# A change to a kernel

A Trainium2 kernel in Tile for eight cores. Each change is traced through the code before it is run; then its result is given, and at the end why.

## The inputs

From the reference program:

~~~python
D_MODEL = 1024
BATCH = 1
SEQ = 256
DEPTH = 2
GRID_W = 64
CTX_LEN = 256
HEAD_DIM = 64
ATTN_WIDTH = D_MODEL // 2
N_HEADS = ATTN_WIDTH // HEAD_DIM
N_KV_HEADS = N_HEADS // 4
GQA_GROUP = N_HEADS // N_KV_HEADS
KV_WIDTH = N_KV_HEADS * HEAD_DIM
ROPE_PAIRS = HEAD_DIM // 4
ROPE_THETA = 10000.0
Q_BLOCK = 128
ATTN_SCALE = HEAD_DIM ** -0.5
LRU_WIDTH = D_MODEL // 4
LRU_BLOCKS = 4
LRU_BLOCK = LRU_WIDTH // LRU_BLOCKS
LRU_CONV_W = 4
LRU_PAD = (2, 1)
LRU_C = 8.0
SC_WIDTH = D_MODEL // 4
SC_CONV_W = 3
SC_PAD = (1, 1)
MIX_WIDTH = ATTN_WIDTH + LRU_WIDTH + SC_WIDTH
IN_WIDTH = ATTN_WIDTH + 2 * KV_WIDTH + 2 * LRU_WIDTH + 3 * SC_WIDTH
D_FF = (8 * D_MODEL // 3 + 127) // 128 * 128
N_MOD = 9
EPS = 1e-6
kernel_name = 'hymba_style_diffusion_hybrid_block'
~~~

The reference program's inputs, by name, type and shape, before any split over the cores:

~~~text
x: bfloat16 [1, 256, 1024]
c: bfloat16 [1, 1024]
ctx: bfloat16 [1, 256, 1024]
c_ctx: bfloat16 [1024]
w_mod: bfloat16 [2, 1024, 9216]
b_mod: bfloat16 [2, 9216]
norm_g: bfloat16 [2, 3, 1024]
w_ffn_in: bfloat16 [2, 2, 1024, 5632]
w_ffn_out: bfloat16 [2, 2, 2816, 1024]
w_in: bfloat16 [2, 1024, 2048]
q_norm_g: bfloat16 [2, 64]
k_norm_g: bfloat16 [2, 64]
lru_conv_w: bfloat16 [2, 4, 256]
lru_conv_b: bfloat16 [2, 256]
lru_wa: bfloat16 [2, 2, 4, 64, 64]
lru_ba: bfloat16 [2, 2, 256]
lru_wx: bfloat16 [2, 2, 4, 64, 64]
lru_bx: bfloat16 [2, 2, 256]
lru_lambda: bfloat16 [2, 2, 256]
sc_conv_w: bfloat16 [2, 3, 256]
sc_conv_b: bfloat16 [2, 256]
grp_norm_g: bfloat16 [2, 1024]
w_out: bfloat16 [2, 1024, 1024]
final_norm_g: bfloat16 [1024]
~~~

## The kernel

This version passes the check below. Parts that the changes do not touch are left out, as marked.

~~~python
import math
import ml_dtypes
import numpy as np
from concourse import mybir
import concourse.bass as bass
from concourse.kernels.custom_comms.mesh import tile_mesh_einops_device
AF = mybir.ActivationFunctionType
OP = mybir.AluOpType
AX = mybir.AxisListType
BF = mybir.dt.bfloat16
F32 = mybir.dt.float32
F16 = mybir.dt.float16
# ... lines 13 to 15 left out
N = 256
HN = 128
DFF = 352
CH = ((0, 128), (128, 128), (256, 96))
TW = 131
MAGIC = 1597463007.0
# ... lines 22 to 53 left out
def kernel(tc, ins, outs):
    nc = tc.nc
    out = outs[0]
    ins = {k: v[tuple([slice(None)] * len(v.shape))] for k, v in ins.items()}
    pid = nc.partition_id()
    kvh = pid // 4
    odd = pid % 2
    oth32 = (pid // 2) * 64 + (1 - odd) * 32
# ... lines 62 to 68 stand in the diff
    I32 = mybir.dt.int32
    with tc.sbuf_pool(name="w", bufs=1) as wp, tc.sbuf_pool(name="c", bufs=1) as cp, \
# ... lines 71 to 78 stand in the diff
        other = bass.ds(oth32, 32)
        PA = cp.tile([40, 128], BF, name="PA")
        d(out=PA[0:8], in_=ins["c_ctx"].rearrange("(k p) -> k p", p=128))
# ... lines 82 to 119 stand in the diff
            v = ins["w_in"][l].rearrange("(k p) n -> p k n", p=128)
            cols = [(0, 64, pid * 64), (64, 64, kvh * 64 + 512), (128, 32, pid * 32 + 768), (160, 32, oth32 + 768),
# ... lines 122 to 178 stand in the diff
        load_win(1, 1)
        load_wout(1, 1)
        idf = fc[:, 0:128]
        permf = fc[:, 128:256]
        blkf = fc[:, 256:384]
        cosf = fc[:, 384:640]
        sinf = fc[:, 640:896]
        idb = bc[:, 0:128]
        cbm = bc[0:64, 128:256]
        gsel = bc[:, 256:260]
        oneb = bc[:, 260:261]
        idh = cp.tile([128, 128], F16, name="idh")
        id0 = cp.tile([128, 128], F32, name="id0")
        eps = cp.tile([128, 1], F32, name="eps")
# ... lines 193 to 198 stand in the diff
        def small(shape, dt=F32):
            return pS_.tile(shape, dt, name="s")
        def rsqrt(src, n, scale, tag):
# ... lines 202 to 213 stand in the diff
            for t in range(2):
                mm(ps[:, t * 128:(t + 1) * 128], y[:, t:t + 1].to_broadcast([128, 128]), id0[:], start=True, stop=True)
            rb = rbt[h][rbi[h] % 2]
            rbi[h] += 1
            act(rb[:, 0:N], ps[:], AF.Copy)
            return rb
# ... lines 220 to 226 stand in the diff
            return ps
        def mod_ag(ps, nt, tag):
            sb = sp.tile([128, nt * 2], F32, name=f"ms{tag}")
            V.tensor_copy(sb[:], ps[:, 0:nt, :].rearrange("p t v -> p (t v)"))
# ... lines 231 to 253 stand in the diff
            sq = sp.tile([128, N], BF, name=f"sq{h}")
            act(sq[:], xr[h][:], AF.Square)
            V.tensor_scalar(S[:, 0:HN].bitcast(F16), xr[h][:], gcol, None, OP.mult)
            if sh is None:
# ... lines 258 to 264 stand in the diff
            V.tensor_copy(S[:, HN + 1:TW], ps[:])
# ... lines 266 to 298 stand in the diff
                if j not in bank:
                    bank[j] = pO.tile([128, 2, N], F32, name="o")
                for q in range(2):
# ... lines 302 to 327 stand in the diff
            x2 = sp.tile([128, N], F32, name=f"xr{h}", bufs=2)
            V.scalar_tensor_tensor(x2[:], ps[:], gate[l][:, n, h:h + 1], xr[h][:], OP.mult, OP.add)
# ... lines 330 to 337 stand in the diff
            sd = cp.tile([128, 3, 32], BF, name=f"sd{l}")
            for j in range(3):
                V.tensor_scalar(sd[64:96, j, :], idb[64:96, 64:96], P[64:96, 8 + j:9 + j], None, OP.mult)
            pg = cp.tile([128, 128], F32, name=f"pg{l}")
            V.tensor_scalar(pg[:], permf, P[:, 0:1], None, OP.mult)
            cg = cp.tile([128, N], F32, name=f"cosg{l}")
# ... lines 344 to 358 stand in the diff
            act(t1[:, 2:3], t1[:, 1:2], AF.Exp, scale=-1.0)
            act(t1[:, 3:4], t1[:, 2:3], AF.Ln, bias=1.0)
            s8 = cp.tile([64, 2], F32, name=f"s8{l}")
# ... lines 362 to 373 stand in the diff
                ps = pa.tile([128, 258], F32, name="a")
                for k in range(8):
                    mm(ps[:], WM[:, k, i * 128:(i + 1) * 128], rhs(T, k), start=(k == 0), stop=(k == 7))
# ... lines 377 to 397 stand in the diff
            mm(pn[:], blkf, sq[:], start=True, stop=True)
            pgt = pO.tile([128, N], F32, name="o")
            mm(pgt[:], gw[l][64:128, :], uc[64:128], start=True, stop=True)
            rq = sp.tile([128, N], F32, name="rq")
            act(rq[:], pn[:], AF.Ln, bias=eps[:])
            act(rq[:], rq[:], AF.Exp, scale=-0.5)
            tg = sp.tile([128, N], F32, name="tg")
            act(tg[:], pgt[:], AF.Relu, bias=gb[:])
            act(tg[:], tg[:], AF.Exp, scale=-1.0, bias=cl[:])
# ... lines 407 to 413 stand in the diff
                if full:
                    V.tensor_scalar(qT[:], zn[0:64], P[0:64, 0:1], None, OP.mult)
                V.tensor_scalar(ksl, zn[64:128], P[64:128, 0:1], None, OP.mult)
            else:
                pp = small([128, N])
                mm(pp[:], pg[:], zn[:], start=True, stop=True)
                t1 = sp.tile([128, N], F32, name="rt1")
# ... lines 421 to 443 left out
            if full:
                pSs = []
                for t in range(2):
                    pS = pa.tile([128, 512], F32, name="a")
                    mm(pS[:, 0:nk * 128], qT[:, t * 128:(t + 1) * 128], kT[:, 0:nk * 128], start=True, stop=True)
                    pSs.append(pS)
                for t in range(2):
                    st = sp.tile([128, 4], F32, name="smx", bufs=2)
                    V.tensor_reduce(st[:, 0:1], pSs[t][:, 0:nk * 128], AX.X, OP.max)
                    V.tensor_scalar(st[:, 1:2], st[:, 0:1], -0.125, None, OP.mult)
                    pr = sp.tile([128, 512], F16, name="prob", bufs=2)
                    act(pr[:, 0:nk * 128], pSs[t][:, 0:nk * 128], AF.Exp, scale=0.125, bias=st[:, 1:2], accum_out=st[:, 2:3])
# ... lines 456 to 462 stand in the diff
            hf = sp.tile([32, N], F32, name="hf", bufs=2)
            hb = sp.tile([32, N], F32, name="hb", bufs=2)
            i0 = 0.0 if h == 0 else hst[l][0][:, N - 1:N]
            i1 = 0.0 if h == 0 else hst[l][1][:, 0:1]
            V.tensor_tensor_scan(hf[:], aa[0:32], xi[0:32], i0, OP.mult, OP.add)
            dgs = []
            for t in range(2 if full else 0):
                V.reciprocal(sts[t][:, 3:4], sts[t][:, 2:3])
                dg = sp.tile([128, 128], F16, name="dg", bufs=2)
                V.tensor_scalar(dg[:], idh[:], sts[t][:, 3:4], None, OP.mult)
                dgs.append(dg)
            V.tensor_tensor_scan(hb[:, ::-1], aa[32:64, ::-1], xi[32:64, ::-1], i1, OP.mult, OP.add)
# ... lines 475 to 480 stand in the diff
                for kt in range(nk):
                    mm(pT[:, kt, :], prs[t][:, kt * 128:(kt + 1) * 128], dgs[t][:], start=True, stop=True)
                pTs.append(pT)
            PTs = []
            for t in range(2):
                PT = sp.tile([128, 4, 128], F16, name="PT", bufs=2)
                if t == 0:
                    act(PT[:, 0:nk], pTs[t][:, 0:nk], AF.Copy)
                else:
                    V.tensor_copy(PT[:, 0:nk], pTs[t][:, 0:nk])
                PTs.append(PT)
            po = pO.tile([64, N], F32, name="o")
# ... lines 493 to 499 stand in the diff
            zg = Z[96:128]
            act(G, zg, AF.Square)
            k0 = 2.0 * math.sqrt(2.0 / math.pi)
            V.tensor_scalar(G, G, 0.044715 * k0, k0, OP.mult, OP.add)
            V.tensor_tensor(G, G, zg, OP.mult)
            act(G, G, AF.Relu, bias=cl[96:128])
            act(G, G, AF.Exp, scale=-1.0, bias=cl[96:128])
# ... lines 507 to 519 left out
            act(sqm[:], raw[:], AF.Square)
            M = sp.tile([128, HN + 8], F32, name=f"M{h}")
            V.tensor_scalar(M[:, 0:HN].bitcast(F16), raw[:], P[:, 12:13], None, OP.mult)
            ps = small([128, 2, 4])
            for t in range(2):
                mm(ps[:, t, :], sqm[:, t * 128:(t + 1) * 128], gsel, start=True, stop=True)
            V.tensor_copy(M[:, HN:HN + 8], ps[:].rearrange("p t g -> p (t g)"))
# ... lines 527 to 535 stand in the diff
            y = rsqrt(ss[:], 8, 1.0, "m")
            se = sp.tile([128, 2, 128], F32, name="sse")
            V.tensor_copy(se[:].rearrange("p t (g c) -> p (t g) c", g=4), y[:].unsqueeze(2).broadcast_to([128, 8, 32]))
            ps = small([128, N])
            for t in range(2):
# ... lines 541 to 547 stand in the diff
                V.tensor_tensor(mn[:, 2 * q:2 * q + 2], MT[:, 2 * q:2 * q + 2, 0:HN].bitcast(F16),
                                rm[:].unsqueeze(1).broadcast_to([128, 2, N]), OP.mult)
            for r in range(8):
                mm(po[:], wmo[l][:, r, :], mn[:, r], start=(r == 0), stop=(r == 7))
            x2 = sp.tile([128, N], F32, name=f"xr{h}", bufs=2)
# ... lines 553 to 656 stand in the diff
            rc = rsqrt(rs[:], 2, 1.0 / 1024, 1)
            for t in range(2):
                ps = pa.tile([128, 8, 128], F16, name="a")
                for r in range(8):
                    nc.tensor.transpose(ps[:, r, :], T[:, r, t * 64:(t + 1) * 64].bitcast(F16), idh[:])
                ob = sp.tile([128, 8, 128], BF, name="ob", bufs=2)
                V.tensor_scalar(ob[:, 0:4], ps[:, 0:4], rc[:, t:t + 1], None, OP.mult)
                act(ob[:, 4:8], ps[:, 4:8], AF.Copy, scale=rc[:, t:t + 1])
                nc.sync.dma_start(out=out[0, t * 128:(t + 1) * 128, :], in_=ob[:].rearrange("p r d -> p (r d)"))
~~~

## The check

Each version is built for the chip and then run in the instruction-level simulator with its race detector on. The run must end, and the outputs must be finite and agree with the reference within bounds. A version can fail by a data race, a semaphore race, a deadlock, NaN or inf, wrong values, a read of memory that it has not written, or a refusal by the build. The simulator fills memory that was never written with NaN and refuses most reads of bytes that still belong to an earlier tile. Tile gives a tile its slot at its first write; tiles of one tag take their slots in the order in which the code first writes them, while other ready work may be reordered; a deadlock over slots is found when the kernel is built.

## Change 1, to the kernel above

~~~diff
--- before.py
+++ after.py
@@ -62,7 +62,13 @@
     f32c, bfc = _consts()
     f32d = nc.inline_tensor(f32c, name="f32c")
     bfd = nc.inline_tensor(bfc.astype(ml_dtypes.bfloat16), name="bfc")
-    act = nc.scalar.activation
+    table = [None]
+    def act(out, in_, func, **kw):
+        need = {AF.Exp: "natural_log_exp_and_others", AF.Ln: "natural_log_exp_and_others", AF.Silu: "silu_and_others"}.get(func)
+        if need and need != table[0]:
+            nc.scalar.preload_act_table_set(need)
+            table[0] = need
+        return nc.scalar.activation(out, in_, func, **kw)
     V = nc.vector
     mm = nc.tensor.matmul
     ET = mybir.EngineType
@@ -71,8 +77,8 @@
             tc.sbuf_pool(name="s", bufs=1) as sp, \
             tc.psum_pool(name="pa", bufs=3) as pa, tc.psum_pool(name="po", bufs=3) as pO, \
             tc.psum_pool(name="ps", bufs=2) as pS_:
-        silu_set = lambda: nc.scalar.preload_act_table_set("silu_and_others")
-        exp_set = lambda: nc.scalar.preload_act_table_set("natural_log_exp_and_others")
+        nc.scalar.preload_act_table_set("silu_and_others")
+        table[0] = "silu_and_others"
         d = nc.scalar.dma_start
         e = nc.sync.dma_start
         own = bass.ds(pid * 32, 32)
@@ -82,38 +88,54 @@
         d(out=PA[8:16], in_=ins["c"][0].rearrange("(k p) -> k p", p=128))
         bc = cp.tile([128, 264], BF, name="bc")
         d(out=bc[:], in_=bfd[:])
-        d(out=PA[16:24], in_=ins["norm_g"][0, 0].rearrange("(k p) -> k p", p=128))
-        d(out=PA[24:40], in_=ins["b_mod"][0, 0:2048].rearrange("(k p) -> k p", p=128))
-        wmA = wp.tile([128, 8, 256], BF, name="wmA")
-        e(out=wmA[:], in_=ins["w_mod"][0].rearrange("(k p) n -> p k n", p=128)[:, :, bass.ds(pid * 256, 256)])
+        e(out=PA[16:24], in_=ins["norm_g"][0, 0].rearrange("(k p) -> k p", p=128))
+        e(out=PA[24:40], in_=ins["b_mod"][0, 0:2048].rearrange("(k p) -> k p", p=128))
+        wmA = wp.tile([128, 8, 256], BF, name="wm256")
+        wmv = [ins["w_mod"][l].rearrange("(k p) n -> p k n", p=128) for l in range(2)]
+        e(out=wmA[:], in_=wmv[0][:, :, bass.ds(pid * 256, 256)])
         xin = [cp.tile([128, 2, 1024], BF, name=f"xin{h}") for h in range(2)]
-        for h, nm in ((0, "ctx"), (1, "x")):
-            e(out=xin[h][:], in_=ins[nm][0].rearrange("(a p) n -> p a n", p=128))
-        win, wout, wmx, wmo = {}, {}, {}, {}
-        paced = []
-        def wload(out, in_, free=False):
-            i = e(out=out, in_=in_)
-            if not free:
-                if len(paced) >= 2:
-                    tc.add_manual_dep(i.ins, paced[-2].ins.name,
+        xsrc = [ins[nm][0].rearrange("(a p) n -> p a n", p=128) for nm in ("ctx", "x")]
+        e(out=xin[0][:], in_=xsrc[0])
+        win, wout, wmx, wmo, wmd = {}, {}, {}, {}, {}
+        queue = []
+        last = [None]
+        credit = [0.0]
+        def later(cost, out, in_):
+            queue.append((cost, out, in_))
+        def pump(us):
+            credit[0] += us
+            while queue and credit[0] > 0:
+                cost, o, i_ = queue.pop(0)
+                credit[0] -= cost
+                i = e(out=o, in_=i_)
+                if last[0] is not None:
+                    tc.add_manual_dep(i.ins, last[0].ins.name,
                                       mybir.DependencyInfo(mybir.DependencyClass.Sync, mybir.DependencyReason.DATA),
                                       reason="pace")
-                paced.append(i)
-        def load_win(l, f, free=False):
+            if not queue:
+                credit[0] = 0.0
+        def load_win(l, f):
             a = wp.tile([128, 8, 704], BF, name="win", bufs=2)
             v = ins["w_ffn_in"][l, f].rearrange("(k p) n -> p k n", p=128)
             for q in range(4):
                 ks = slice(q * 2, q * 2 + 2)
                 for g in range(2):
-                    wload(a[:, ks, g * DFF:(g + 1) * DFF], v[:, ks, bass.ds(pid * DFF + 2816 * g, DFF)], free)
+                    later(0.55, a[:, ks, g * DFF:(g + 1) * DFF], v[:, ks, bass.ds(pid * DFF + 2816 * g, DFF)])
             win[l, f] = a
-        def load_wout(l, f, free=False):
+        def load_wout(l, f):
             b = wp.tile([128, 3, 1024], BF, name="wou", bufs=2)
             o = ins["w_ffn_out"][l, f]
-            wload(b[:, 0, :], o[0:128], free)
-            wload(b[:, 1, :], o[128:256], free)
-            wload(b[0:96, 2, :], o[256:352], free)
+            later(0.75, b[:, 0, :], o[0:128])
+            later(0.75, b[:, 1, :], o[128:256])
+            later(0.6, b[0:96, 2, :], o[256:352])
             wout[l, f] = b
+        def load_mod(l, m0, m1, bufs):
+            n = (m1 - m0) * 128
+            t = wp.tile([128, 8, n], BF, name=f"wm{n}", bufs=bufs)
+            step = 4 if n < 700 else 2
+            for q in range(0, 8, step):
+                later(0.36 * n * step / 512, t[:, q:q + step, :], wmv[l][:, q:q + step, bass.ds(1024 * m0 + pid * n, n)])
+            wmd[l, m0] = t
         def load_mix(l):
             a = wp.tile([128, 8, 384], BF, name=f"wmx{l}")
             b = wp.tile([128, 8, 128], BF, name=f"wmo{l}")
@@ -122,57 +144,58 @@
                     (192, 32, pid * 32 + 1536), (224, 32, pid * 32 + 1280),
                     (256, 64, kvh * 64 + 640), (320, 32, pid * 32 + 1792), (352, 32, pid * 32 + 1024)]
             for o, n, s in cols:
-                wload(a[:, :, o:o + n], v[:, :, bass.ds(s, n)])
+                later(0.5 if n == 32 else 0.75, a[:, :, o:o + n], v[:, :, bass.ds(s, n)])
             w = ins["w_out"][l]
-            wload(b[0:64], w[0:512].rearrange("(r p) n -> p r n", p=64))
-            wload(b[64:96], w[512:768].rearrange("(r p) n -> p r n", p=32))
-            wload(b[96:128], w[768:1024].rearrange("(r p) n -> p r n", p=32))
+            later(0.75, b[0:64], w[0:512].rearrange("(r p) n -> p r n", p=64))
+            later(0.4, b[64:96], w[512:768].rearrange("(r p) n -> p r n", p=32))
+            later(0.4, b[96:128], w[768:1024].rearrange("(r p) n -> p r n", p=32))
             wmx[l], wmo[l] = a, b
-        load_win(0, 0, True)
         PR = cp.tile([26, 2, 128], BF, name="PR")
         V.memset(PR[:], 0.0)
+        PM = cp.tile([13, 2, 128], BF, name="PM")
+        V.memset(PM[:], 0.0)
         do = bass.ds(pid * 128, 128)
-        e(out=PR[13:22], in_=ins["b_mod"].rearrange("l (m e) -> m l e", m=9)[:, :, do])
-        e(out=PR[22:25], in_=ins["norm_g"].rearrange("l n e -> n l e")[:, :, do])
-        e(out=PR[25:26, 0], in_=ins["final_norm_g"].unsqueeze(0)[:, do])
-        load_wout(0, 0, True)
-        wmB = wp.tile([128, 8, 1152], BF, name="wmB")
-        v = ins["w_mod"][0].rearrange("(k p) n -> p k n", p=128)
-        for q in range(4):
-            ks = slice(q * 2, q * 2 + 2)
-            wload(wmB[:, ks, 0:896], v[:, ks, bass.ds(2048 + pid * 896, 896)], True)
         fc = cp.tile([128, 896], F32, name="fc")
-        e(out=fc[:], in_=f32d[:])
-        e(out=PR[0:1, :, 0:64], in_=ins["q_norm_g"].unsqueeze(0))
-        e(out=PR[0:1, :, 64:128], in_=ins["k_norm_g"].unsqueeze(0))
-        e(out=PR[1:5, :, 0:32], in_=ins["lru_conv_w"].rearrange("l j c -> j l c")[:, :, own])
-        e(out=PR[1:5, :, 32:64], in_=ins["lru_conv_w"].rearrange("l j c -> j l c")[:, :, other])
-        for o in (0, 32, 64):
-            e(out=PR[5:6, :, o:o + 32], in_=ins["lru_conv_b"].unsqueeze(0)[:, :, own])
-        e(out=PR[5:6, :, 96:128], in_=ins["lru_conv_b"].unsqueeze(0)[:, :, other])
-        for l in range(2):
-            e(out=PR[6:7, l, 0:64].rearrange("a (d e) -> a d e", d=2), in_=ins["lru_ba"][l].unsqueeze(0)[:, :, own])
-            e(out=PR[6:7, l, 64:128].rearrange("a (d e) -> a d e", d=2), in_=ins["lru_bx"][l].unsqueeze(0)[:, :, own])
-            e(out=PR[7:8, l, 0:64].rearrange("a (d e) -> a d e", d=2), in_=ins["lru_lambda"][l].unsqueeze(0)[:, :, own])
-        e(out=PR[8:11, :, 64:96], in_=ins["sc_conv_w"].rearrange("l j c -> j l c")[:, :, own])
-        e(out=PR[11:12, :, 96:128], in_=ins["sc_conv_b"].unsqueeze(0)[:, :, own])
-        e(out=PR[12:13, :, 0:64], in_=ins["grp_norm_g"].unsqueeze(0)[:, :, bass.ds(pid * 64, 64)])
-        e(out=PR[12:13, :, 64:96], in_=ins["grp_norm_g"].unsqueeze(0)[:, :, bass.ds(pid * 32 + 512, 32)])
-        e(out=PR[12:13, :, 96:128], in_=ins["grp_norm_g"].unsqueeze(0)[:, :, bass.ds(pid * 32 + 768, 32)])
         gw = [cp.tile([128, 128], BF, name=f"gw{l}") for l in range(2)]
         ocol = bass.ds(odd * 32, 32)
+        def p(out, in_):
+            later(0.4, out, in_)
+        load_win(0, 0)
+        later(1.6, xin[1][:], xsrc[1])
+        load_mod(0, 2, 5, 1)
+        p(PR[13:22], ins["b_mod"].rearrange("l (m e) -> m l e", m=9)[:, :, do])
+        p(PR[22:25], ins["norm_g"].rearrange("l n e -> n l e")[:, :, do])
+        p(PR[25:26, 0], ins["final_norm_g"].unsqueeze(0)[:, do])
+        load_wout(0, 0)
+        later(1.4, fc[:], f32d[:])
+        p(PM[0:1, :, 0:64], ins["q_norm_g"].unsqueeze(0))
+        p(PM[0:1, :, 64:128], ins["k_norm_g"].unsqueeze(0))
+        p(PM[1:5, :, 0:32], ins["lru_conv_w"].rearrange("l j c -> j l c")[:, :, own])
+        p(PM[1:5, :, 32:64], ins["lru_conv_w"].rearrange("l j c -> j l c")[:, :, other])
+        for o in (0, 32, 64):
+            p(PM[5:6, :, o:o + 32], ins["lru_conv_b"].unsqueeze(0)[:, :, own])
+        p(PM[5:6, :, 96:128], ins["lru_conv_b"].unsqueeze(0)[:, :, other])
+        for l in range(2):
+            p(PM[6:7, l, 0:64].rearrange("a (d e) -> a d e", d=2), ins["lru_ba"][l].unsqueeze(0)[:, :, own])
+            p(PM[6:7, l, 64:128].rearrange("a (d e) -> a d e", d=2), ins["lru_bx"][l].unsqueeze(0)[:, :, own])
+            p(PM[7:8, l, 0:64].rearrange("a (d e) -> a d e", d=2), ins["lru_lambda"][l].unsqueeze(0)[:, :, own])
+        p(PM[8:11, :, 64:96], ins["sc_conv_w"].rearrange("l j c -> j l c")[:, :, own])
+        p(PM[11:12, :, 96:128], ins["sc_conv_b"].unsqueeze(0)[:, :, own])
+        p(PM[12:13, :, 0:64], ins["grp_norm_g"].unsqueeze(0)[:, :, bass.ds(pid * 64, 64)])
+        p(PM[12:13, :, 64:96], ins["grp_norm_g"].unsqueeze(0)[:, :, bass.ds(pid * 32 + 512, 32)])
+        p(PM[12:13, :, 96:128], ins["grp_norm_g"].unsqueeze(0)[:, :, bass.ds(pid * 32 + 768, 32)])
         for l in range(2):
             for o, nm in ((0, "lru_wa"), (64, "lru_wx")):
                 w = ins[nm][l].rearrange("d b k e -> (b k) d e")
                 for p0, rows in ((64, own), (96, other)):
-                    e(out=gw[l][p0:p0 + 32, o:o + 64].rearrange("p (d e) -> p d e", d=2), in_=w[rows, :, ocol])
+                    p(gw[l][p0:p0 + 32, o:o + 64].rearrange("p (d e) -> p d e", d=2), w[rows, :, ocol])
         load_mix(0)
+        load_mod(0, 5, 9, 1)
         load_win(0, 1)
         load_wout(0, 1)
-        wmod1 = wp.tile([128, 8, 1152], BF, name="wmB")
-        v = ins["w_mod"][1].rearrange("(k p) n -> p k n", p=128)
-        for q in range(8):
-            wload(wmod1[:, q, :], v[:, q, bass.ds(pid * 1152, 1152)])
+        load_mod(1, 0, 3, 1)
+        load_mod(1, 3, 7, 1)
+        load_mod(1, 7, 9, 1)
         load_win(1, 0)
         load_wout(1, 0)
         load_mix(1)
@@ -193,6 +216,7 @@
         tiny = cp.tile([128, 1], F32, name="tiny")
         cl = cp.tile([128, 1], F32, name="cl")
         PC = cp.tile([128, 2, 26], F32, name="PC")
+        PX = cp.tile([128, 2, 13], F32, name="PX")
         PCA = cp.tile([128, 40], F32, name="PCA")
         rbt = [[cp.tile([128, 258], F32, name=f"rb{h}{i}") for i in range(2)] for h in range(2)]
         rbi = [0, 0]
@@ -202,12 +226,16 @@
             v = sp.tile([128, n], F32, name=f"nv{tag}")
             y = sp.tile([128, n], F32, name=f"ny{tag}")
             a = sp.tile([128, n], F32, name=f"na{tag}")
-            V.tensor_scalar(v[:], src, scale, 1e-6, OP.mult, OP.add)
-            V.tensor_scalar(y[:].bitcast(I32), v[:].bitcast(I32), -0.5, MAGIC, OP.mult, OP.add)
-            for _ in range(3):
-                V.tensor_tensor(a[:], y[:], y[:], OP.mult)
-                V.scalar_tensor_tensor(a[:], a[:], -0.5, v[:], OP.mult, OP.mult)
-                V.scalar_tensor_tensor(y[:], a[:], 1.5, y[:], OP.add, OP.mult)
+            V.tensor_scalar(v[:], src, 0.5 * scale, 0.5e-6, OP.mult, OP.add)
+            V.tensor_scalar(y[:].bitcast(I32), v[:].bitcast(I32), -0.5, MAGIC - 4194304.0, OP.mult, OP.add)
+            for _ in range(2):
+                if n == 2:
+                    for t in range(2):
+                        V.scalar_tensor_tensor(a[:, t:t + 1], y[:, t:t + 1], v[:, t:t + 1], y[:, t:t + 1], OP.mult, OP.mult)
+                else:
+                    V.tensor_tensor(a[:], y[:], y[:], OP.mult)
+                    V.tensor_tensor(a[:], a[:], v[:], OP.mult)
+                V.scalar_tensor_tensor(y[:], a[:], 1.5, y[:], OP.subtract, OP.mult)
             return y
         def bcast_rows(h, y):
             ps = small([128, N])
@@ -220,7 +248,7 @@
         xr = [None, None]
         gpr, gate, shs = {}, {}, {}
         def mod_mm(w, nt):
-            ps = pO.tile([128, 72, 2], F32, name="o")
+            ps = pS_.tile([128, 72, 2], F32, name="s")
             for j in range(nt):
                 for k in range(8):
                     mm(ps[:, j, :], w[:, k, j * 128:(j + 1) * 128], c2[:, k, :], start=(k == 0), stop=(k == 7))
@@ -231,23 +259,24 @@
             G = sp.tile([128, 8, nt * 2], F32, name=f"mg{tag}")
             tile_mesh_einops_device(tc, G[:], sb[:], repeat="R p f -> S p R f", replica_groups=G8, stream=2)
             return G
-        def mod_fin(l, G, nt, m0):
-            md = sp.tile([128, 9, 2], F32, name=f"md{l}")
+        for l in range(2):
+            gpr[l] = cp.tile([128, 3, 2], F32, name=f"gpr{l}")
+            gate[l] = cp.tile([128, 3, 2], F32, name=f"gate{l}")
+            shs[l] = cp.tile([128, 3, 2, 2], F16, name=f"shs{l}")
+        def mod_fin(l, G, m0, m1):
+            k = m1 - m0
+            md = sp.tile([128, k, 2], F32, name=f"md{m0}")
             gv = G[:].rearrange("p r f -> p (r f)").rearrange("p (m r v) -> p m r v", r=8, v=2)
-            V.tensor_copy(md[:, m0:9].unsqueeze(2), gv[:, :, bass.ds(pid, 1), :])
-            V.tensor_tensor(md[:, m0:9], md[:, m0:9], PC[:, l, 13 + m0:22].unsqueeze(2).broadcast_to([128, 9 - m0, 2]), OP.add)
-            mdj = md[:].rearrange("p (n k) v -> p n k v", k=3)
-            n0 = 1 if m0 else 0
-            g = cp.tile([128, 3, 2], F32, name=f"gpr{l}")
-            V.tensor_scalar(g[:, n0:3], mdj[:, n0:3, 1, :], 1.0, None, OP.add)
-            V.tensor_tensor(g[:, n0:3], g[:, n0:3], PC[:, l, 22 + n0:25].unsqueeze(2).broadcast_to([128, 3 - n0, 2]), OP.mult)
-            gt = cp.tile([128, 3, 2], F32, name=f"gate{l}")
-            V.tensor_scalar(gt[:], mdj[:, :, 2, :], 0.5, None, OP.mult)
-            V.tensor_copy(gt[:, 1, :], mdj[:, 1, 2, :])
-            s = cp.tile([128, 3, 2, 2], F16, name=f"shs{l}")
-            V.memset(s[:], 0.0)
-            V.tensor_copy(s[:, n0:3, :, 0], mdj[:, n0:3, 0, :])
-            gpr[l], gate[l], shs[l] = g, gt, s
+            V.tensor_copy(md[:].unsqueeze(2), gv[:, :, bass.ds(pid, 1), :])
+            V.tensor_tensor(md[:], md[:], PC[:, l, 13 + m0:13 + m1].unsqueeze(2).broadcast_to([128, k, 2]), OP.add)
+            for m in range(m0, m1):
+                n = m // 3
+                if m % 3 == 0:
+                    V.tensor_copy(shs[l][:, n, :, 0], md[:, m - m0])
+                elif m % 3 == 1:
+                    V.tensor_scalar(gpr[l][:, n], md[:, m - m0], 1.0, PC[:, l, 22 + n:23 + n], OP.add, OP.mult)
+                else:
+                    V.tensor_scalar(gate[l][:, n], md[:, m - m0], 1.0 if n == 1 else 0.5, None, OP.mult)
         Tb = [None, None]
         def norm_send(h, gcol, sh):
             S = sp.tile([128, TW], F32, name=f"S{h}", bufs=2)
@@ -258,7 +287,7 @@
                 V.memset(S[:, HN:HN + 1], 0.0)
             else:
                 V.tensor_copy(S[:, HN:HN + 1].bitcast(F16), sh)
-            yield
+            yield 1.0, 1.9
             ps = small([128, 2])
             for t in range(2):
                 mm(ps[:, t:t + 1], sq[:, t * 128:(t + 1) * 128], oneb, start=True, stop=True)
@@ -266,33 +295,48 @@
             T = sp.tile([128, 8, TW], F32, name=f"T{h}", bufs=2)
             tile_mesh_einops_device(tc, T[:], S[:], repeat="R p f -> S p R f", replica_groups=G8, stream=h)
             Tb[h] = T
-        def rstd_bcast(h, T):
+            yield 0.1, 2.7
+        def rstd(h, T):
             ssum = sp.tile([128, 2], F32, name=f"ssum{h}")
             V.tensor_reduce(ssum[:], T[:, :, HN + 1:TW].rearrange("p r t -> p t r"), AX.X, OP.add)
-            return bcast_rows(h, rsqrt(ssum[:], 2, 1.0 / 1024, h))
+            return rsqrt(ssum[:], 2, 1.0 / 1024, h)
         rx = [None, None]
         def rhs(T, k):
             return T[:, k, 0:HN + 1].bitcast(F16)
-        def ffn(l, f, h, rb=None):
+        def ffn(l, f, h, rb=None, mid=None):
             W, WO = win[l, f], wout[l, f]
             T = Tb[h]
             hid = sp.tile([128, 3, N], F16, name=f"hid{h}")
-            for c, (o, m) in enumerate(CH):
-                z = []
+            def imm(c, g):
+                o, m = CH[c]
+                ps = pa.tile([128, 258], F32, name="a")
+                for k in range(8):
+                    last[0] = mm(ps[0:m], W[:, k, g * DFF + o:g * DFF + o + m], rhs(T, k), start=(k == 0), stop=(k == 7))
+                return ps
+            z, sg = {}, {}
+            def ev(c, g, ps):
+                m = CH[c][1]
+                zz = sp.tile([128, 258], F32, name=f"z{g}", bufs=2)
+                V.tensor_tensor(zz[0:m], ps[0:m], rb[0:m], OP.mult)
+                z[c, g] = zz
+                if g == 0:
+                    sg[c] = sp.tile([128, N], F32, name="sg", bufs=2)
+                    act(sg[c][0:m], zz[0:m, 0:N], AF.Silu, bias=zz[0:m, N:N + 1])
+                else:
+                    V.scalar_tensor_tensor(hid[0:m, c], zz[0:m, 0:N], zz[0:m, N:N + 1], sg[c][0:m], OP.add, OP.mult)
+            y = rstd(h, T) if rb is None else None
+            p0 = imm(0, 0)
+            yield 1.05, 1.05
+            p1 = imm(0, 1)
+            if rb is None:
+                rb = bcast_rows(h, y)
+            ev(0, 0, p0)
+            ev(0, 1, p1)
+            yield 1.05, 1.05
+            for c in (1, 2):
                 for g in range(2):
-                    ps = pa.tile([128, 258], F32, name="a")
-                    for k in range(8):
-                        mm(ps[0:m], W[:, k, g * DFF + o:g * DFF + o + m], rhs(T, k), start=(k == 0), stop=(k == 7))
-                    if rb is None:
-                        rb = rstd_bcast(h, T)
-                    zz = sp.tile([128, 258], F32, name=f"z{g}", bufs=2)
-                    V.tensor_tensor(zz[0:m], ps[0:m], rb[0:m], OP.mult)
-                    z.append(zz)
-                    if g == 0:
-                        sg = sp.tile([128, N], F32, name="sg", bufs=2)
-                        act(sg[0:m], zz[0:m, 0:N], AF.Silu, bias=zz[0:m, N:N + 1])
-                V.scalar_tensor_tensor(hid[0:m, c], z[1][0:m, 0:N], z[1][0:m, N:N + 1], sg[0:m], OP.add, OP.mult)
-                yield
+                    ev(c, g, imm(c, g))
+                    yield 1.05, 1.05
             pt = sp.tile([128, 8, N], F16, name=f"pt{h}")
             bank = {}
             def omm(j, cs):
@@ -302,26 +346,27 @@
                     dd = (2 * j + q) * 128
                     for c in cs:
                         o, m = CH[c]
-                        mm(bank[j][:, q, :], WO[0:m, c, dd:dd + 128], hid[0:m, c], start=(c == 0), stop=(c == 2))
+                        last[0] = mm(bank[j][:, q, :], WO[0:m, c, dd:dd + 128], hid[0:m, c], start=(c == 0 and q == 0), stop=(c == 2 and q == 1))
             def oev(j):
                 if j % 2 == 0:
                     act(pt[:, 2 * j:2 * j + 2, :], bank[j][:], AF.Copy)
                 else:
                     V.tensor_copy(pt[:, 2 * j:2 * j + 2, :], bank[j][:])
-            omm(0, (0, 1, 2))
-            oev(0)
-            omm(1, (0, 1, 2))
-            oev(1)
-            yield
-            omm(2, (0, 1, 2))
-            oev(2)
+            for j in range(3):
+                omm(j, (0, 1))
+            yield 1.6, 1.6
+            if mid is not None:
+                mid()
+            for j in range(3):
+                omm(j, (2,))
+                oev(j)
+            yield 0.8, 0.8
             omm(3, (0, 1, 2))
             oev(3)
             rx[h] = sp.tile([128, 8, N], F16, name=f"rx{h}")
             tile_mesh_einops_device(tc, rx[h][:], pt[:], rearrange="R P S F -> S P R F", replica_groups=G8, stream=h)
-        def post(l, n, h, gcol, sh, skip=1):
-            for _ in range(skip):
-                yield
+            yield 0.8, 3.6
+        def post(l, n, h, gcol, sh):
             ps = small([128, N])
             for r in range(8):
                 mm(ps[:], idh[:], rx[h][:, r, :], start=(r == 0), stop=(r == 7))
@@ -330,8 +375,9 @@
             xr[h] = x2
             yield from norm_send(h, gcol, sh)
         mc = {}
+        s8s = {}
         def mix_consts(l):
-            P = PC[:, l, :]
+            P = PX[:, l, :]
             cd = cp.tile([64, 4, 128], BF, name=f"cd{l}")
             for j in range(4):
                 V.tensor_scalar(cd[:, j, :], cbm, P[0:64, 1 + j:2 + j], None, OP.mult)
@@ -344,15 +390,10 @@
             V.tensor_scalar(cg[:], cosf, P[:, 0:1], None, OP.mult)
             gb = cp.tile([128, 1], F32, name=f"gb{l}")
             V.tensor_scalar(gb[:], P[:, 6:7], CL, None, OP.add)
-            ub = [cp.tile([128, N + 3], F16, name=f"ub{l}{h}") for h in range(2)]
-            tb = [cp.tile([128, N + 2], F16, name=f"tb{l}{h}") for h in range(2)]
-            for h in range(2):
-                nc.gpsimd.memset(ub[h][:], 0.0)
-                nc.gpsimd.memset(tb[h][:], 0.0)
-            mc[l] = [cd, sd, pg, cg, None, gb, ub, tb,
+            mc[l] = [cd, sd, pg, cg, gb,
                      cp.tile([64, 512], F16, name=f"kT{l}"), cp.tile([128, 4, 64], F16, name=f"v{l}")]
         def lam_consts(l):
-            lam = PC[0:64, l, 7:8]
+            lam = PX[0:64, l, 7:8]
             t1 = sp.tile([64, 4], F32, name="lamt")
             act(t1[:, 0:1], lam, AF.Relu, scale=-1.0)
             act(t1[:, 1:2], lam, AF.Abs)
@@ -362,12 +403,15 @@
             V.tensor_tensor(t1[:, 0:1], t1[:, 0:1], t1[:, 3:4], OP.add)
             V.tensor_scalar(s8[:, 0:1], t1[:, 0:1], -8.0, None, OP.mult)
             V.tensor_scalar(s8[:, 1:2], t1[:, 0:1], -16.0, None, OP.mult)
-            mc[l][4] = s8
+            s8s[l] = s8
         hst = {}
+        ub = [cp.tile([128, N + 3], F16, name=f"ub{h}") for h in range(2)]
+        tb = [cp.tile([128, N + 2], F16, name=f"tb{h}") for h in range(2)]
         MTb = [None, None]
         def mixer(l, h, full):
-            P = PC[:, l, :]
-            cd, sd, pg, cosg, s8, gb, ub, tb, kT, vs = mc[l]
+            P = PX[:, l, :]
+            cd, sd, pg, cosg, gb, kT, vs = mc[l]
+            s8 = s8s[l]
             T = Tb[h]
             WM = wmx[l]
             def inproj(i):
@@ -377,21 +421,24 @@
                 return ps
             z = [sp.tile([128, 258], F32, name=f"z{i}", bufs=2) for i in range(3)]
             bias = [t[:, N:N + 1] for t in z]
+            y = rstd(h, T)
             pB = inproj(1)
-            rb = rstd_bcast(h, T)
+            yield 1.0, 1.0
+            pA = inproj(0)
+            rb = bcast_rows(h, y)
             V.tensor_tensor(z[1][:], pB[:], rb[:], OP.mult)
-            pA = inproj(0)
             V.tensor_tensor(z[0][:], pA[:], rb[:], OP.mult)
+            yield 1.0, 1.0
             U = ub[h]
             act(U[:, 2:N + 2], z[1][:, 0:N], AF.Identity, bias=bias[1])
             sq = sp.tile([128, N], F32, name="sqA")
             act(sq[:], z[0][:, 0:N], AF.Square, bias=bias[0])
+            pC = inproj(2)
             pc = pO.tile([128, N], F32, name="o")
             for j in range(4):
                 mm(pc[:], cd[:, j, :], U[0:64, j:j + N], start=(j == 0), stop=(j == 3))
-            pC = inproj(2)
             V.tensor_tensor(z[2][:], pC[:], rb[:], OP.mult)
-            yield
+            yield 1.0, 1.2
             uc = sp.tile([128, N], F16, name="uc")
             act(uc[64:128], pc[64:128], AF.Identity, bias=P[64:128, 5:6])
             pn = small([128, N])
@@ -407,7 +454,7 @@
             zn = sp.tile([128, N], F32, name="zn")
             V.scalar_tensor_tensor(zn[:], z[0][:, 0:N], bias[0], rq[:], OP.add, OP.mult)
             act(tg[:], tg[:], AF.Ln, bias=1.0)
-            yield
+            yield 2.2, 2.4
             qT = sp.tile([64, N], F16, name="qT", bufs=2)
             ksl = kT[:, h * N:(h + 1) * N]
             if h == 0:
@@ -456,7 +503,7 @@
                     prs.append(pr)
                     sts.append(st)
             V.tensor_copy(vs[:, 2 * h:2 * h + 2, :], pv[:])
-            yield
+            yield 3.0, 3.5
             xi = sp.tile([64, N], F32, name="xi")
             V.tensor_tensor(xi[:], a2[:], ii[:], OP.mult)
             V.scalar_tensor_tensor(xi[:], pc[0:64], P[0:64, 5:6], xi[:], OP.add, OP.mult)
@@ -475,6 +522,7 @@
             hst[l] = (hf, hb)
             if not full:
                 return
+            yield 1.0, 1.0
             pTs = []
             for t in range(2):
                 pT = pO.tile([128, 4, 128], F32, name="o")
@@ -493,7 +541,7 @@
             for t in range(2):
                 for kt in range(nk):
                     mm(po[:, t * 128:(t + 1) * 128], vs[:, kt, :], PTs[t][:, kt, :], start=(kt == 0), stop=(kt == nk - 1))
-            yield
+            yield 1.0, 1.2
             raw = sp.tile([128, N], F32, name="raw", bufs=2)
             gq = sp.tile([128, N], F32, name="gq")
             G = gq[96:128]
@@ -527,9 +575,8 @@
             MT = sp.tile([128, 8, HN + 8], F32, name=f"MT{h}")
             tile_mesh_einops_device(tc, MT[:], M[:], repeat="R p f -> S p R f", replica_groups=G8, stream=h)
             MTb[h] = MT
-        def mix_out(l, h, gcol, sh, skip=1):
-            for _ in range(skip):
-                yield
+            yield 3.0, 6.0
+        def mix_out(l, h, gcol, sh):
             MT = MTb[h]
             ss = sp.tile([128, 8], F32, name="ssm")
             V.tensor_reduce(ss[:], MT[:, :, HN:HN + 8].rearrange("p r m -> p m r"), AX.X, OP.add)
@@ -541,7 +588,7 @@
                 mm(ps[:, t * 128:(t + 1) * 128], se[:, t], id0[:], start=True, stop=True)
             rm = sp.tile([128, N], F16, name="rmx")
             act(rm[:], ps[:], AF.Copy)
-            yield
+            yield 0.5, 2.0
             mn = sp.tile([128, 8, N], F16, name="mixn")
             po = small([128, N])
             for q in range(4):
@@ -553,104 +600,144 @@
             V.scalar_tensor_tensor(x2[:], po[:], gate[l][:, 1, h:h + 1], xr[h][:], OP.mult, OP.add)
             xr[h] = x2
             yield from norm_send(h, gcol, sh)
-        def run(main, *sides):
-            sides = [s for s in sides if s is not None]
-            for _ in main:
-                for s in sides:
-                    next(s, None)
-            for s in sides:
-                for _ in s:
-                    pass
-        with tc.manual_schedule(engines={ET.PE, ET.Activation, ET.DVE, ET.Pool}):
-            silu_set()
+        def startup():
             V.memset(eps[:], 1e-6)
             V.memset(tiny[:], 1e-18)
             V.memset(cl[:], CL)
             for h in range(2):
                 for i in range(2):
                     nc.gpsimd.memset(rbt[h][i][:], 1.0)
+                nc.gpsimd.memset(ub[h][:], 0.0)
+                nc.gpsimd.memset(tb[h][:], 0.0)
+                V.memset(shs[h][:], 0.0)
             ps = small([128, 16], BF)
             nc.tensor.transpose(ps[:], PA[0:16, :], idb[0:16, 0:16])
+            act(c2[:].rearrange("p k v -> p v k"), ps[:].rearrange("p (v k) -> p v k", v=2), AF.Silu)
+            V.tensor_copy(id0[:], idb)
+            V.tensor_copy(idh[:], idb)
+            psA = mod_mm(wmA, 2)
+            pump(1.2)
+            GA = mod_ag(psA, 2, "A")
+            return GA
+        def xprep(h, tag):
+            pool = pO if tag == "o" else pa
+            banks = []
+            for q in range(2):
+                t = pool.tile([128, 4, N], BF, name=tag)
+                for k in range(4):
+                    for a in range(2):
+                        kk = 4 * q + k
+                        nc.tensor.transpose(t[:, k, a * 128:(a + 1) * 128], xin[h][:, a, kk * 128:(kk + 1) * 128], idb)
+                banks.append(t)
+            ss = sp.tile([128, 2], F32, name=f"ssum{h}")
+            junk = sp.tile([128, 1024], BF, name="junk")
+            for t in range(2):
+                act(junk[:], xin[h][:, t, :], AF.Square, accum_out=ss[:, t:t + 1])
+            y = rsqrt(ss[:], 2, 1.0 / 1024, h)
+            t = small([128, N], BF)
+            for a in range(2):
+                nc.tensor.transpose(t[:, a * 128:(a + 1) * 128], xin[h][:, a, bass.ds(pid * 128, 128)], idb)
+            rb = bcast_rows(h, y)
+            xr[h] = sp.tile([128, N], F32, name=f"xr{h}", bufs=2)
+            V.tensor_copy(xr[h][:], t[:])
+            return banks, rb
+        def xfin(h, banks, fg, fs):
+            T = sp.tile([128, 8, TW], F32, name=f"T{h}", bufs=2)
+            shv = T[:, :, HN:HN + 1].bitcast(F16)
+            for k in range(8):
+                src = banks[k // 4][:, k % 4, :]
+                if k % 2 == 0:
+                    V.tensor_scalar(T[:, k, 0:HN].bitcast(F16), src, fg[:, k, h:h + 1], None, OP.mult)
+                else:
+                    act(T[:, k, 0:HN].bitcast(F16), src, AF.Copy, scale=fg[:, k, h:h + 1])
+            V.tensor_copy(shv[:, :, 0:1], fs[:, :, h:h + 1])
+            V.memset(shv[:, :, 1:2], 0.0)
+            Tb[h] = T
+        def modB():
+            for l in range(2):
+                t = small([128, 26], BF)
+                nc.tensor.transpose(t[:], PR[:, l, :], idb[0:26, 0:26])
+                V.tensor_copy(PC[:, l, :], t[:])
+            mod_fin(0, mod_ag(mod_mm(wmd[0, 2], 3), 3, "B"), 2, 5)
+        def mods(l, m0, m1):
+            G = mod_ag(mod_mm(wmd[l, m0], m1 - m0), m1 - m0, f"{m0}")
+            yield 1.0, 3.0
+            mod_fin(l, G, m0, m1)
+            yield 0.5, 0.5
+        def mcols():
+            for l in range(2):
+                t = small([128, 13], BF)
+                nc.tensor.transpose(t[:], PM[:, l, :], idb[0:13, 0:13])
+                V.tensor_copy(PX[:, l, :], t[:])
+        def mconsts():
+            mcols()
+            mix_consts(0)
+        def nrm(l, n, h):
+            return gpr[l][:, n, h:h + 1], shs[l][:, n, h]
+        def stream0(rb):
+            yield from ffn(0, 0, 0, rb, modB)
+            yield from post(0, 0, 0, *nrm(0, 1, 0))
+            for l in range(2):
+                lam_consts(l)
+            yield from mixer(0, 0, True)
+            yield from mix_out(0, 0, *nrm(0, 2, 0))
+            yield from ffn(0, 1, 0)
+            yield from post(0, 2, 0, *nrm(1, 0, 0))
+            yield from ffn(1, 0, 0)
+            yield from post(1, 0, 0, *nrm(1, 1, 0))
+            yield from mixer(1, 0, False)
+        def stream1(GA, fg, fs):
+            banks, rb = xprep(1, "a")
+            xfin(1, banks, fg, fs)
+            yield 1.5, 5.0
+            yield from ffn(0, 0, 1, rb, mconsts)
+            yield from post(0, 0, 1, *nrm(0, 1, 1))
+            yield from mods(0, 5, 9)
+            yield from mixer(0, 1, True)
+            yield from mods(1, 0, 3)
+            yield from mods(1, 3, 7)
+            yield from mods(1, 7, 9)
+            yield from mix_out(0, 1, *nrm(0, 2, 1))
+            yield from ffn(0, 1, 1)
+            mix_consts(1)
+            yield from post(0, 2, 1, *nrm(1, 0, 1))
+            yield from ffn(1, 0, 1)
+            yield from post(1, 0, 1, *nrm(1, 1, 1))
+            yield from mixer(1, 1, True)
+            yield from mix_out(1, 1, *nrm(1, 2, 1))
+            yield from ffn(1, 1, 1)
+            yield from post(1, 2, 1, PC[:, 0, 25:26], None)
+        with tc.manual_schedule(engines={ET.PE, ET.Activation, ET.DVE, ET.Pool}):
             c2 = cp.tile([128, 8, 2], F16, name="c2")
-            act(c2[:].rearrange("p k v -> p v k"), ps[:].rearrange("p (v k) -> p v k", v=2), AF.Silu)
-            psA = mod_mm(wmA, 2)
-            GA = mod_ag(psA, 2, "A")
+            GA = startup()
+            pump(4.5)
             ps = small([128, 40], BF)
             nc.tensor.transpose(ps[:], PA[:], idb[0:40, 0:40])
             V.tensor_copy(PCA[:], ps[:])
-            V.tensor_copy(id0[:], idb)
-            V.tensor_copy(idh[:], idb)
-            ys = []
-            for h in range(2):
-                ss = sp.tile([128, 2], F32, name=f"ssum{h}")
-                junk = sp.tile([128, 1024], BF, name="junk")
-                for t in range(2):
-                    act(junk[:], xin[h][:, t, :], AF.Square, accum_out=ss[:, t:t + 1])
-                ys.append(rsqrt(ss[:], 2, 1.0 / 1024, h))
-            rb0 = [bcast_rows(h, ys[h]) for h in range(2)]
-            for h in range(2):
-                t = small([128, N], BF)
-                for a in range(2):
-                    nc.tensor.transpose(t[:, a * 128:(a + 1) * 128], xin[h][:, a, bass.ds(pid * 128, 128)], idb)
-                xr[h] = sp.tile([128, N], F32, name=f"xr{h}", bufs=2)
-                V.tensor_copy(xr[h][:], t[:])
+            banks, rb = xprep(0, "o")
             gA = GA[:].rearrange("p r (t v) -> p (r t) v", v=2)
             fg = sp.tile([128, 8, 2], F32, name="fg")
             fs = sp.tile([128, 8, 2], F32, name="fs")
             V.tensor_tensor(fg[:], gA[:, 8:16], PCA[:, 32:40].unsqueeze(2).broadcast_to([128, 8, 2]), OP.add)
             V.scalar_tensor_tensor(fg[:], fg[:], 1.0, PCA[:, 16:24].unsqueeze(2).broadcast_to([128, 8, 2]), OP.add, OP.mult)
             V.tensor_tensor(fs[:], gA[:, 0:8], PCA[:, 24:32].unsqueeze(2).broadcast_to([128, 8, 2]), OP.add)
-            for h in range(2):
-                T = sp.tile([128, 8, TW], F32, name=f"T{h}", bufs=2)
-                shv = T[:, :, HN:HN + 1].bitcast(F16)
-                V.tensor_copy(shv[:, :, 0:1], fs[:, :, h:h + 1])
-                V.memset(shv[:, :, 1:2], 0.0)
-                for k in range(8):
-                    t = pa.tile([128, N], BF, name="a")
-                    for a in range(2):
-                        nc.tensor.transpose(t[:, a * 128:(a + 1) * 128], xin[h][:, a, k * 128:(k + 1) * 128], idb)
-                    if k % 2 == 0:
-                        V.tensor_scalar(T[:, k, 0:HN].bitcast(F16), t[:], fg[:, k, h:h + 1], None, OP.mult)
-                    else:
-                        act(T[:, k, 0:HN].bitcast(F16), t[:], AF.Copy, scale=fg[:, k, h:h + 1])
-                Tb[h] = T
-            def mods0():
-                yield
-                yield
-                yield
-                for l in range(2):
-                    t = small([128, 26], BF)
-                    nc.tensor.transpose(t[:], PR[:, l, :], idb[0:26, 0:26])
-                    V.tensor_copy(PC[:, l, :], t[:])
-                mod_fin(0, mod_ag(mod_mm(wmB, 7), 7, "B"), 7, 2)
-            def mconsts():
-                for l in range(2):
-                    mix_consts(l)
-                    yield
-            def mods1():
-                yield
-                mod_fin(1, mod_ag(mod_mm(wmod1, 9), 9, "1"), 9, 0)
-            def nrm(l, n, h):
-                return gpr[l][:, n, h:h + 1], shs[l][:, n, h]
-            run(ffn(0, 0, 0, rb0[0]), mods0())
-            run(ffn(0, 0, 1, rb0[1]), post(0, 0, 0, *nrm(0, 1, 0)), mconsts())
-            exp_set()
-            for l in range(2):
-                lam_consts(l)
-            run(mixer(0, 0, True), post(0, 0, 1, *nrm(0, 1, 1)))
-            run(mixer(0, 1, True), mix_out(0, 0, *nrm(0, 2, 0)), mods1())
-            silu_set()
-            run(ffn(0, 1, 0), mix_out(0, 1, *nrm(0, 2, 1), skip=0))
-            run(ffn(0, 1, 1), post(0, 2, 0, *nrm(1, 0, 0)))
-            run(ffn(1, 0, 0), post(0, 2, 1, *nrm(1, 0, 1)))
-            run(ffn(1, 0, 1), post(1, 0, 0, *nrm(1, 1, 0)))
-            exp_set()
-            run(mixer(1, 0, False), post(1, 0, 1, *nrm(1, 1, 1)))
-            run(mixer(1, 1, True))
-            silu_set()
-            run(mix_out(1, 1, *nrm(1, 2, 1)))
-            run(ffn(1, 1, 1))
-            run(post(1, 2, 1, PC[:, 0, 25:26], None))
+            xfin(0, banks, fg, fs)
+            pump(6.0)
+            gens = [stream0(rb), stream1(GA, fg, fs)]
+            ready = [0.0, 3.0]
+            clock = 0.0
+            while any(g is not None for g in gens):
+                s = min((i for i in range(2) if gens[i] is not None), key=lambda i: ready[i])
+                t = max(clock, ready[s])
+                try:
+                    busy, lat = next(gens[s])
+                except StopIteration:
+                    gens[s] = None
+                    continue
+                pump(0.7 * (t + busy - clock))
+                clock = t + busy
+                ready[s] = t + lat
+            pump(100.0)
             T = Tb[1]
             rs = sp.tile([128, 2], F32, name="rs")
             V.tensor_reduce(rs[:], T[:, :, HN + 1:TW].rearrange("p r t -> p t r"), AX.X, OP.add)
~~~

### Trace

1. Hunks in order.
 - `act` becomes a wrapper that loads table sets.
 - Loads move to `queue`; `pump(us)` issues them. Tags become `wm256`, `wm384`, `wm512`. `PM`/`PX` split off `PR`/`PC`.
 - `rsqrt` uses a halved argument and two iterations. `mod_mm` moves to tag `s`. `mod_fin` goes per row into preallocated `gpr`, `gate`, `shs`.
 - Generators yield `(busy, lat)`; `ffn` is split, with `start=(c == 0 and q == 0)`. `ub`/`tb` are shared by both layers, `s8s` is separate, and the mixer gains yields.
 - `startup`, `xprep`, `xfin`, `stream0`, `stream1` and a clock loop replace `run`.

2. `rsqrt`: v is x/2, so its exponent is one lower; half of 2^23 is 4194304, which matches `MAGIC - 4194304.0`. Each pass gives y·(a − 1.5), which flips the sign; two passes restore it. For `n == 2`, `y[:, t:t+1]`, a [P,1] scalar `v[:, t:t+1]` and `y` again are legal operands in SBUF. Closed.

3. PSUM in `omm`: a bank holds two 256-column fp32 halves, 2 KiB. Does half q=1 lack its clear? The Trainium skill's PSUM page says a first-flagged matmul clears bits over the whole bank and that later writes overwrite where the bit is clear. Only (c=0,q=0) starts; (c=0,q=1) then overwrites, and c=1 and c=2 add. No second start occurs in that bank while its sums are open. Closed by the flag expression.

4. `xprep` tiles are [128,4,256] bf16, 2048 bytes, one bank each. Two of three `o` or `a` slots are held until `xfin`, called before that stream's next yield or, for h=0, before the loop. `ffn` holds three `o` banks across its yield of 1.6; what the other stream does there follows from the schedule in step 7.

5. Deferred loads: is each write emitted before its first read in code order? A reader traced ahead of its DMA has no edge from it. `pump` pops an item while `credit[0] > 0`, so an item is issued exactly when the sum of costs before it is below the total credit C. Costs in queue order:
 - win(0,0): 8 × 0.55 = 4.4, ending 4.4.
 - `xin[1]` 1.6, ending 6.0.
 - mod(0,2,5): n=384, 1.08 × 2, ending 8.16.
 - `PR`: 3 × 0.4, ending 9.36.
 - wout(0,0): 2.1, ending 11.46.
 - `fc`: 1.4, ending 12.86.
 - `PM`: 2+2+3+1+6+2+3 = 19 items, 7.6, ending 20.46.
 - `gw`: 8 items, 3.2, ending 23.66.
 - mix(0) column items start at: 0→23.66, 64→24.41, 128→25.16, 160→25.66, 192→26.16, 224→26.66, 256→27.16, 320→27.91, 352→28.41.

6. Credit before the loop: `pump(1.2)`, `pump(4.5)`, `pump(6.0)` make 11.7. Inside it, `pump(0.7 * (t + busy - clock))` telescopes, so C = 11.7 + 0.7·clock after each trip. The reset to zero needs an empty queue, which is not reached here.

7. The loop by hand (s, t, clock after, ready after), starting with ready = [0, 3.0]:
 - s0: three `ffn(0,0,0)` steps, clock 3.15, r0 3.15.
 - s1: `xprep(1)`/`xfin`, clock 4.65, r1 8.15. C was 13.905, so `xin[1]` is issued.
 - s0: three steps to 7.8; the 1.6 step at t=7.8 gives clock 9.4, r0 9.4.
 - s1: first `ffn` step, 10.45; it uses only tag `a`.
 - s0: `modB` step, 11.25. It reads mod(0,2,5) and `PR`, both below 11.7: issued.
 - s1: 12.3. s0: last `ffn` step, 13.1, r0 = 15.9.
 - s1: 14.15, 15.2, 16.25.
 - s0: `post`, t=16.25, clock 17.25, r0 18.15.
 - s1: 18.3. s0: the 0.1 step, t=18.3, clock 18.4, r0 21.0.
 - s1: the 1.6 step, 20.0; `mconsts` step at t=20.0, clock 20.8; last step, 21.6, r1 = 24.4.
 `mconsts` sees C = 25.7 > 20.46, so `PM` and `fc` are written. Stream 0 opens no `o` bank between stream 1's 1.6 step and its evacuation.

8. Trip at t=21.6: s0 runs `lam_consts` and the first mixer step. C = 11.7 + 15.12 = 26.82. `inproj(1)` reads columns 128:256; the last needed item starts at 26.66, below 26.82. Issued, by 0.16. Yield 1.0, 1.0: clock 22.6, C = 27.52, r0 22.6.

9. Trip at t=22.6: r0 is below r1 = 24.4, so s0 again. `inproj(0)` reads 0:128: issued. Clock 23.6, C = 28.22, r0 23.6. That pump issues the item for 320 (27.91).

10. Trip at t=23.6: 23.6 < 24.4, so s0 again, and this step executes `pC = inproj(2)`, that is `mm(ps[:], WM[:, k, i * 128:(i + 1) * 128], ...)` with i=2: columns 256:384. The item for 352 starts at 28.41, and C is 28.22. It is still in `queue`. Columns 352:384 of `wmx0` have no writer emitted before this read. Does anything else write them? `wmx0` has its own tag in `wp`, and its only writers are the `later` entries. Could the DMA still land first? It is emitted after this step (C becomes 28.92) and carries `add_manual_dep` on the last `imm`/`omm` matmul; as a write to a tile already read, it is ordered behind the reads. So the matmul reads unwritten bytes on every schedule.

11. Could the shortfall be a count error? The nine widths sum to 384: three of 64 at 0.75 and six of 32 at 0.5. The gap of 0.19 exceeds any float rounding. `pump` is a new name, so no unprinted old line adds credit.

12. Later places: `mods(0,5,9)` first runs near clock 31.0, C = 33.4, with its last item starting at 31.90: issued. Tags `wm384`, `wm512` and `wm256` are each rewritten by layer 1 through slot waits.

13. Forecast: the arithmetic, PSUM flags and bank use close. The first certain fault is the third mixer step of `stream0`: `inproj(2)` is emitted before the load of columns 352:384. Those bytes were never written, so a read of unwritten memory is met first; NaN in `pC` and `z[2]` would be its consequence.

Verdict before the run: it reads memory that it has not written, or goes out of bounds (chance of passing: 6 in 100).

### Result

The version read memory that it had not written, or went out of bounds.

~~~text
concourse.bass_interp.WorkerFailure: Worker process crashed during simulation: 1 (exit code 1), 2 (exit code 1), 4 (exit code 1), 5 (exit code 1), 6 (exit code 1), 7 (exit code 1), 8 (exit code 1)
Worker 1 raised RuntimeError: Attempt to read data for sbuf tensor wmx0_142 (id: 19) accessed memory that's partially uninitialized
(The other workers' errors are in this exception's `raised`, and on stderr.)
~~~

## Trying a fix

Step 10 found this fault: at clock 23.6 the credit is 28.22, but the item for columns 352:384 of `wmx0` starts at 28.41, so `inproj(2)` precedes its writer. The message's partially uninitialized `wmx0_142` is that tile. A repair must tie issue to the reader, not to the estimate.

~~~diff
--- before.py
+++ after.py
@@ -101,16 +101,24 @@
         last = [None]
         credit = [0.0]
+        added = [0]
+        due = {}
         def later(cost, out, in_):
             queue.append((cost, out, in_))
+            added[0] += 1
+        def send():
+            cost, o, i_ = queue.pop(0)
+            credit[0] -= cost
+            i = e(out=o, in_=i_)
+            if last[0] is not None:
+                tc.add_manual_dep(i.ins, last[0].ins.name,
+                                  mybir.DependencyInfo(mybir.DependencyClass.Sync, mybir.DependencyReason.DATA),
+                                  reason="pace")
+        def need(key):
+            while added[0] - len(queue) < due[key]:
+                send()
         def pump(us):
             credit[0] += us
             while queue and credit[0] > 0:
-                cost, o, i_ = queue.pop(0)
-                credit[0] -= cost
-                i = e(out=o, in_=i_)
-                if last[0] is not None:
-                    tc.add_manual_dep(i.ins, last[0].ins.name,
-                                      mybir.DependencyInfo(mybir.DependencyClass.Sync, mybir.DependencyReason.DATA),
-                                      reason="pace")
+                send()
             if not queue:
                 credit[0] = 0.0
@@ -130,4 +138,5 @@
             later(0.6, b[0:96, 2, :], o[256:352])
             wout[l, f] = b
+            due["ffn", l, f] = added[0]
         def load_mod(l, m0, m1, bufs):
             n = (m1 - m0) * 128
@@ -137,4 +146,5 @@
                 later(0.36 * n * step / 512, t[:, q:q + step, :], wmv[l][:, q:q + step, bass.ds(1024 * m0 + pid * n, n)])
             wmd[l, m0] = t
+            due["mod", l, m0] = added[0]
         def load_mix(l):
             a = wp.tile([128, 8, 384], BF, name=f"wmx{l}")
@@ -151,4 +161,5 @@
             later(0.4, b[96:128], w[768:1024].rearrange("(r p) n -> p r n", p=32))
             wmx[l], wmo[l] = a, b
+            due["mix", l] = added[0]
         PR = cp.tile([26, 2, 128], BF, name="PR")
         V.memset(PR[:], 0.0)
@@ -190,4 +201,5 @@
                 for p0, rows in ((64, own), (96, other)):
                     p(gw[l][p0:p0 + 32, o:o + 64].rearrange("p (d e) -> p d e", d=2), w[rows, :, ocol])
+        due["cols"] = added[0]
         load_mix(0)
         load_mod(0, 5, 9, 1)
@@ -305,4 +317,5 @@
             return T[:, k, 0:HN + 1].bitcast(F16)
         def ffn(l, f, h, rb=None, mid=None):
+            need(("ffn", l, f))
             W, WO = win[l, f], wout[l, f]
             T = Tb[h]
@@ -414,4 +427,5 @@
             s8 = s8s[l]
             T = Tb[h]
+            need(("mix", l))
             WM = wmx[l]
             def inproj(i):
@@ -661,4 +675,5 @@
             mod_fin(0, mod_ag(mod_mm(wmd[0, 2], 3), 3, "B"), 2, 5)
         def mods(l, m0, m1):
+            need(("mod", l, m0))
             G = mod_ag(mod_mm(wmd[l, m0], m1 - m0), m1 - m0, f"{m0}")
             yield 1.0, 3.0
@@ -666,4 +681,5 @@
             yield 0.5, 0.5
         def mcols():
+            need("cols")
             for l in range(2):
                 t = small([128, 13], BF)
~~~

`need` issues the queue in order at least up to the last piece that its reader uses, and still charges the cost, so pacing elsewhere stays. At the first mixer it sends the missing columns and `wmo0`; the dependency that `send` adds to each is on a matmul already emitted, so it makes no cycle. By the hand schedule the three `o` banks of `ffn` never meet a mixer's `pc` or `po`. What remains is a hidden fault in left-out lines or in the collectives' new interleaving. Chance of passing: 77 in 100.

The patched version passed the check.

The run confirms that the emission order now holds; the patched version was not run on a chip. The patch cures the fault and gives up a little pacing: the first mixer step sends six loads at once, `wmo0`'s three included. "A repair must tie issue to the reader" is too strong: over 0.19 more credit would have emitted this load in time. Queue order covers `xprep` and `modB`. No run tested the other `need` calls alone.

## Why change 1 failed

The rule that decides the case is how Tile orders a load and its reader: it follows the order in which the code emits them, so a load gets ahead of its reader only if it is emitted ahead of it, and here a cost estimate chose that moment while no line tied it to the reader. Before the change, `load_mix(0)` emitted its loads directly, ahead of the mixer.

A chip would be harmed (not run): the engines are ordered only by semaphores, as the Trainium skill's architecture page says, and the emitted order gives this matmul none from the load, so it would take whatever SBUF held.

The trace in hindsight. The forecast was right. Step 10 decided it, on the costs of step 5, the credit of step 6 and the clock of steps 7 to 9. The message bears it out as far as the tensor; it does not name the instruction. Step 13's NaN in `z[2]` was not run. The failing run did not reach the later places of step 12. The patched version passed them, but with `need` in front of `mods`, so its run does not test the credit count there.

To carry over. When loads move from up-front emission to a queue released by a cost estimate, compare for each reader the cost queued ahead of its last load with the credit at that step, or find a line that drains those loads first.
